# Instance normalisation over rows: all transfers moved to the gpsimd DMA queue with an unrolled schedule, running DMA semaphore counts and a relayed load signal

A Trainium2 kernel in Tile, reviewed for correctness before it was run.

## The reference

~~~python
import numpy as np
def setup_inputs():
    batch = 256
    channels = 256
    length = 4096
    return {
        "x": np.random.randn(batch, channels, length).astype(np.float32),
        "eps": np.float32(1e-5),
    }
def reference(x: np.ndarray, eps: np.float32) -> np.ndarray:
    mean = np.mean(x, axis=2, keepdims=True)
    var = np.var(x, axis=2, keepdims=True)
    return ((x - mean) / np.sqrt(var + eps)).astype(np.float32)
import numpy as _np_drawn
_drawn = setup_inputs
def setup_inputs():
    _np_drawn.random.seed(60284312)
    return _drawn()
~~~

## The kernel before

This version passed the check below.

~~~python
from contextlib import ExitStack
import concourse.bass as bass
import concourse.tile as tile
from concourse import bass_utils, mybir
from concourse._compat import with_exitstack
@with_exitstack
def kernel_body(
    ctx: ExitStack,
    tc: tile.TileContext,
    x: bass.AP,
    eps: bass.AP,
    out: bass.AP,
):
    nc = tc.nc
    fp32 = mybir.dt.float32
    AX = mybir.AxisListType
    AF = mybir.ActivationFunctionType
    ALU = mybir.AluOpType
    P = 128
    K = 4
    BUFS = 3
    Q = 3072
    x_flat = x.flatten_outer_dims()
    out_flat = out.flatten_outer_dims()
    n, d = x_flat.shape
    assert n % (P * K) == 0 and d & (d - 1) == 0
    ntiles = n // (P * K)
    x_t = x_flat.rearrange("(t p k) d -> t p k d", p=P, k=K)
    out_t = out_flat.rearrange("(t p k) d -> t p k d", p=P, k=K)
    assert ntiles == 128
    half = K // 2
    pool = ctx.enter_context(tc.tile_pool(name="pool", bufs=1))
    psum = ctx.enter_context(tc.tile_pool(name="psum", bufs=1, space=bass.MemoryType.PSUM))
    eps_tile = pool.tile([P, 1], fp32)
    junk = psum.tile([P, d], fp32)
    X = [pool.tile([P, K, d], fp32, name=f"x{s}") for s in range(BUFS)]
    mean, ss, std, rstd, nbias = (
        [pool.tile([P, K], fp32, name=f"{name}{s}") for s in range(BUFS)]
        for name in ("mean", "ss", "std", "rstd", "nbias")
    )
    loaded = [nc.alloc_semaphore(f"loaded{s}") for s in range(BUFS + 1)]
    stored = [nc.alloc_semaphore(f"stored{s}") for s in range(BUFS + 1)]
    own_v = nc.alloc_semaphore("own_v")
    own_a = nc.alloc_semaphore("own_a")
    means = nc.alloc_semaphore("means")
    stds = nc.alloc_semaphore("stds")
    scaled = nc.alloc_semaphore("scaled")
    done = [nc.alloc_semaphore(f"done{s}") for s in range(BUFS + 1)]
    ready = nc.alloc_semaphore("ready")
    def take(engine, sem, count):
        engine.wait_ge(sem, count)
        engine.sem_clear(sem)
    V, A, S = nc.vector, nc.scalar, nc.sync
    def vector_tile(s, r0=0, k=K, ld=None, dn=None):
        x = X[s]
        ld = loaded[s] if ld is None else ld
        dn = done[s] if dn is None else dn
        own = 0
        def mine(instruction):
            nonlocal own
            own += 1
            return instruction.then_inc(own_v, 1)
        if ld:
            take(V, ld, 16)
        for r in range(r0, r0 + k):
            V.tensor_scalar(
                out=x[:, r, :], in0=x[:, r, :], scalar1=1.0 / d, scalar2=None, op0=ALU.mult, op1=ALU.add,
                accum_out=mean[s][:, r : r + 1],
            ).then_inc(means, 1)
        for b in range(r0, r0 + k, 2):
            c = slice(b, b + 2)
            final = b == r0 + k - 2
            if final:
                take(V, stds, (b - r0) // 2 + 1)
            else:
                V.wait_ge(stds, (b - r0) // 2 + 1)
            mine(V.reciprocal(out=rstd[s][:, c], in_=std[s][:, c]))
            V.wait_ge(own_v, own)
            mine(V.scalar_tensor_tensor(
                out=nbias[s][:, c], in0=mean[s][:, c], scalar=-1.0 / d, in1=rstd[s][:, c], op0=ALU.mult, op1=ALU.mult
            ))
            if final:
                take(V, own_v, own)
            else:
                V.wait_ge(own_v, own)
            if final:
                V.sem_inc(scaled, 1)
            for r in range(b, b + 2):
                c = slice(r, r + 1)
                f = slice(Q, d) if r == r0 + k - 1 else slice(0, d)
                V.tensor_scalar(
                    out=x[:, r, f], in0=x[:, r, f], scalar1=rstd[s][:, c], scalar2=nbias[s][:, c],
                    op0=ALU.mult, op1=ALU.add,
                ).then_inc(dn, 1)
    def scalar_tile(s, r0=0, k=K, ld=None, dn=None):
        x = X[s]
        dn = done[s] if dn is None else dn
        last = r0 + k - 1
        own = 0
        def mine(instruction):
            nonlocal own
            own += 1
            return instruction.then_inc(own_a, 1)
        for r in range(r0, last + 1):
            c = slice(r, r + 1)
            if own:
                A.wait_ge(own_a, own)
            if r == last:
                take(A, means, k)
            else:
                A.wait_ge(means, r - r0 + 1)
            mine(A.activation(
                out=junk, in_=x[:, r, :], func=AF.Square, bias=mean[s][:, c], scale=-float(d), accum_out=ss[s][:, c]
            ))
            if (r - r0) % 2:
                c = slice(r - 1, r + 1)
                if r == last:
                    take(A, own_a, own)
                else:
                    A.wait_ge(own_a, own)
                A.activation(
                    out=std[s][:, c], in_=ss[s][:, c], func=AF.Sqrt, bias=eps_tile, scale=1.0 / d**3
                ).then_inc(stds, 1)
        c = slice(last, last + 1)
        take(A, scaled, 1)
        A.activation(
            out=x[:, last, :Q], in_=x[:, last, :Q], func=AF.Identity, bias=nbias[s][:, c], scale=rstd[s][:, c]
        ).then_inc(dn, 1)
    def rows_of(ap, t):
        if isinstance(t, int):
            return ap[t]
        first, period, count, i = t
        ap = ap[first : first + period * (count - 1) + 1 : period]
        return ap[bass.ds(i, 1)].rearrange("o p k d -> p (o k) d")
    def store(s, t):
        take(S, done[s], K + 1)
        S.dma_start(out=rows_of(out_t, t), in_=X[s][:, :, :]).then_inc(stored[s], 16)
    def load(s, t, wait=True):
        if wait:
            take(S, stored[s], 16)
        S.dma_start(out=X[s][:, :, :], in_=rows_of(x_t, t)).then_inc(loaded[s], 16)
    def half_of(h):
        return slice(h * half, (h + 1) * half)
    def second(sems, s, h):
        return sems[BUFS] if h else sems[s]
    def store_half(s, t, h):
        r = half_of(h)
        take(S, second(done, s, h), half + 1)
        S.dma_start(out=out_t[t][:, r, :], in_=X[s][:, r, :]).then_inc(second(stored, s, h), 16)
    def halves(tile_fn, s, first):
        for h in range(2):
            ld = second(loaded, s, h) if first or h == 0 else False
            tile_fn(s, h * half, half, ld, second(done, s, h))
    last = ntiles - 1
    rounds = (ntiles - 5) // BUFS
    L0 = 2
    with tc.tile_critical():
        with nc.Block() as block:
            @block.sync
            def _(sync):
                for h in range(2):
                    r = half_of(h)
                    S.dma_start(out=X[0][:, r, :], in_=x_t[0][:, r, :]).then_inc(second(loaded, 0, h), 16)
                load(1, 1, wait=False)
                store_half(0, 0, 0)
                store_half(0, 0, 1)
                load(2, 2, wait=False)
                store(1, 1)
                take(S, stored[BUFS], 16)
                load(0, 3)
                with S.Fori(0, rounds) as i:
                    for t in range(L0, L0 + BUFS):
                        store(t % BUFS, (t, BUFS, rounds, i))
                        load((t + 2) % BUFS, (t + 2, BUFS, rounds, i))
                load(last % BUFS, last)
                store((last - 2) % BUFS, last - 2)
                store((last - 1) % BUFS, last - 1)
                store_half(last % BUFS, last, 0)
                store_half(last % BUFS, last, 1)
                for s in ((last - 2) % BUFS, (last - 1) % BUFS, last % BUFS, BUFS):
                    take(S, stored[s], 16)
            @block.vector
            def _(vector):
                V.memset(eps_tile, eps / d**2).then_inc(ready, 1)
                halves(vector_tile, 0, True)
                vector_tile(1)
                with V.Fori(0, rounds) as i:
                    for j in range(BUFS):
                        vector_tile((L0 + j) % BUFS)
                vector_tile((last - 2) % BUFS)
                vector_tile((last - 1) % BUFS)
                halves(vector_tile, last % BUFS, False)
            @block.scalar
            def _(scalar):
                take(A, ready, 1)
                halves(scalar_tile, 0, True)
                scalar_tile(1)
                with A.Fori(0, rounds) as i:
                    for j in range(BUFS):
                        scalar_tile((L0 + j) % BUFS)
                scalar_tile((last - 2) % BUFS)
                scalar_tile((last - 1) % BUFS)
                halves(scalar_tile, last % BUFS, False)
_INS = ['x', 'eps']
_OUTS = [((256, 256, 4096), 'float32')]
_NUMBERS = {'eps': 9.999999747378752e-06}
def kernel(**inputs):
    import numpy as _np
    import concourse.bacc as _bacc
    import concourse.tile as _tile
    from concourse import mybir as _mybir
    from concourse.bass_utils import run_bass_kernel_spmd as _run
    nc = _bacc.Bacc("TRN2", target_bir_lowering=False, num_devices=1)
    arrays, args = {}, []
    for name in _INS:
        if name in _NUMBERS:
            args.append(_NUMBERS[name])
            continue
        a = _np.ascontiguousarray(inputs[name])
        if a.dtype.kind in "iu":
            a = a.astype(_np.int64)
        arrays[f"in_{name}_dram"] = a
        args.append(nc.dram_tensor(f"in_{name}_dram", a.shape, _mybir.dt.from_np(a.dtype), kind="ExternalInput").ap())
    for i, (shape, dtype) in enumerate(_OUTS):
        dt = _mybir.dt.from_np(_np.dtype(dtype))
        args.append(nc.dram_tensor(f"out_{i}_dram", shape, dt, kind="ExternalOutput").ap())
    with _tile.TileContext(nc) as tc:
        kernel_body(tc, *args)
    r = _run(nc, [arrays], core_ids=[0])
    got = tuple(r.results[0][f"out_{i}_dram"] for i in range(len(_OUTS)))
    return got[0]
~~~

## The change

The kernel normalises 65536 rows of 4096 floats in 128 tiles over three SBUF slots, with VectorE and ScalarE sharing the arithmetic. This version issues every load and store from gpsimd in a fully unrolled Python loop. The DMA semaphores are never cleared: `due` records how far each should have counted, and `wait` waits for that total. When a load has landed, gpsimd passes the news to VectorE with a one-count semaphore, `landed`, which VectorE can take and clear inside its runtime loop.

~~~diff
--- before.py
+++ after.py
@@ -46,23 +46,23 @@
     stds = nc.alloc_semaphore("stds")
     scaled = nc.alloc_semaphore("scaled")
     done = [nc.alloc_semaphore(f"done{s}") for s in range(BUFS + 1)]
     ready = nc.alloc_semaphore("ready")
+    landed = [nc.alloc_semaphore(f"landed{h}") for h in range(2)]
     def take(engine, sem, count):
         engine.wait_ge(sem, count)
         engine.sem_clear(sem)
-    V, A, S = nc.vector, nc.scalar, nc.sync
+    V, A, S = nc.vector, nc.scalar, nc.gpsimd
     def vector_tile(s, r0=0, k=K, ld=None, dn=None):
         x = X[s]
-        ld = loaded[s] if ld is None else ld
         dn = done[s] if dn is None else dn
         own = 0
         def mine(instruction):
             nonlocal own
             own += 1
             return instruction.then_inc(own_v, 1)
-        if ld:
-            take(V, ld, 16)
+        if ld is not False:
+            take(V, landed[0] if ld is None else ld, 1)
         for r in range(r0, r0 + k):
             V.tensor_scalar(
                 out=x[:, r, :], in0=x[:, r, :], scalar1=1.0 / d, scalar2=None, op0=ALU.mult, op1=ALU.add,
                 accum_out=mean[s][:, r : r + 1],
@@ -125,61 +125,63 @@
         take(A, scaled, 1)
         A.activation(
             out=x[:, last, :Q], in_=x[:, last, :Q], func=AF.Identity, bias=nbias[s][:, c], scale=rstd[s][:, c]
         ).then_inc(dn, 1)
-    def rows_of(ap, t):
-        if isinstance(t, int):
-            return ap[t]
-        first, period, count, i = t
-        ap = ap[first : first + period * (count - 1) + 1 : period]
-        return ap[bass.ds(i, 1)].rearrange("o p k d -> p (o k) d")
-    def store(s, t):
-        take(S, done[s], K + 1)
-        S.dma_start(out=rows_of(out_t, t), in_=X[s][:, :, :]).then_inc(stored[s], 16)
-    def load(s, t, wait=True):
-        if wait:
-            take(S, stored[s], 16)
-        S.dma_start(out=X[s][:, :, :], in_=rows_of(x_t, t)).then_inc(loaded[s], 16)
+    due = {}
+    def transfer(out, in_, sem):
+        due[sem.name] = due.get(sem.name, 0) + 16
+        S.dma_start(out=out, in_=in_).then_inc(sem, 16)
+    def wait(sem):
+        S.wait_ge(sem, due[sem.name])
     def half_of(h):
         return slice(h * half, (h + 1) * half)
     def second(sems, s, h):
         return sems[BUFS] if h else sems[s]
-    def store_half(s, t, h):
-        r = half_of(h)
-        take(S, second(done, s, h), half + 1)
-        S.dma_start(out=out_t[t][:, r, :], in_=X[s][:, r, :]).then_inc(second(stored, s, h), 16)
+    def load(t, h=None):
+        s = t % BUFS
+        r = slice(0, K) if h is None else half_of(h)
+        transfer(X[s][:, r, :], x_t[t][:, r, :], second(loaded, s, h))
+    def store(t, h=None):
+        s = t % BUFS
+        r = slice(0, K) if h is None else half_of(h)
+        take(S, second(done, s, h), (K if h is None else half) + 1)
+        transfer(out_t[t][:, r, :], X[s][:, r, :], second(stored, s, h))
+    def tell(t, h=None):
+        wait(second(loaded, t % BUFS, h))
+        S.sem_inc(landed[1] if h else landed[0], 1)
     def halves(tile_fn, s, first):
         for h in range(2):
-            ld = second(loaded, s, h) if first or h == 0 else False
+            ld = landed[h] if first or h == 0 else False
             tile_fn(s, h * half, half, ld, second(done, s, h))
     last = ntiles - 1
     rounds = (ntiles - 5) // BUFS
     L0 = 2
     with tc.tile_critical():
         with nc.Block() as block:
-            @block.sync
-            def _(sync):
-                for h in range(2):
-                    r = half_of(h)
-                    S.dma_start(out=X[0][:, r, :], in_=x_t[0][:, r, :]).then_inc(second(loaded, 0, h), 16)
-                load(1, 1, wait=False)
-                store_half(0, 0, 0)
-                store_half(0, 0, 1)
-                load(2, 2, wait=False)
-                store(1, 1)
-                take(S, stored[BUFS], 16)
-                load(0, 3)
-                with S.Fori(0, rounds) as i:
-                    for t in range(L0, L0 + BUFS):
-                        store(t % BUFS, (t, BUFS, rounds, i))
-                        load((t + 2) % BUFS, (t + 2, BUFS, rounds, i))
-                load(last % BUFS, last)
-                store((last - 2) % BUFS, last - 2)
-                store((last - 1) % BUFS, last - 1)
-                store_half(last % BUFS, last, 0)
-                store_half(last % BUFS, last, 1)
-                for s in ((last - 2) % BUFS, (last - 1) % BUFS, last % BUFS, BUFS):
-                    take(S, stored[s], 16)
+            @block.gpsimd
+            def _(gpsimd):
+                load(0, 0)
+                load(0, 1)
+                load(1)
+                load(2)
+                tell(0, 0)
+                tell(0, 1)
+                store(0, 0)
+                store(0, 1)
+                tell(1)
+                for t in range(1, ntiles - 2):
+                    store(t)
+                    wait(stored[(t - 1) % BUFS])
+                    if t == 1:
+                        wait(stored[BUFS])
+                    load(t + 2)
+                    tell(t + 1)
+                store(last - 1)
+                tell(last)
+                store(last, 0)
+                store(last, 1)
+                for s in range(BUFS + 1):
+                    wait(stored[s])
             @block.vector
             def _(vector):
                 V.memset(eps_tile, eps / d**2).then_inc(ready, 1)
                 halves(vector_tile, 0, True)
~~~

## The check

The check is the build for the chip, then a run in the instruction-level simulator with its race detector on. The run must end, and the outputs must be finite and agree with the reference within bounds. The ways it can end:

A. it passes
B. a data race: two accesses to the same memory (SBUF, PSUM or DRAM) that nothing orders, a PSUM bank conflict among them
C. a semaphore race: a wait that different increments can meet, or an increment or clear that is not ordered with a wait and can change what the wait sees
D. deadlock or hang: instructions wait on each other for ever, whether the build finds the cycle, the simulator stops, or the run times out
E. NaN or inf turns up in an output or on the way
F. wrong values: finite, but they differ from the reference by more than the check allows
G. a read of memory that was never written or still holds another tile's data, or an access out of bounds
H. the build refuses the kernel: no space, an operand or instruction that the hardware rules do not allow, or a check of the builder such as low-precision accumulation
I. the chip stops the program with an error

## The review, before the run

**Load to compute.** `tell` does `wait(second(loaded, t % BUFS, h))` and then `S.sem_inc(landed...)`. VectorE does `take(V, landed[0] if ld is None else ld, 1)` before its first read. ScalarE reaches the rows only through `means`, after VectorE. At `tell(t + 1)`, `due` for that slot ends exactly at load t+1, because load t+4 is not yet issued. The wait therefore cannot be met by another transfer.

**Losing a count on `landed[0]`.** This place deserves the least trust: a second increment before VectorE's clear would be wiped, and VectorE would wait for ever.
- Each `tell(t + 1)` follows `store(t)` in gpsimd order.
- `store(t)` takes `done` at 5, four of which VectorE posts after its clear for tile t. The clear therefore precedes the next increment.
- At the start, `tell(0, 0)` and `tell(0, 1)` go to different semaphores, and `tell(1)` follows both half stores.
- At the end, `store(last - 1)` precedes `tell(last)`.

**Number of signals.** `landed[0]` is raised for tiles 0 (first half) and 1 to 127, 128 times in all. VectorE takes it for tile 0, tile 1, 41 × 3 tiles in `Fori` (2 to 124), then 125, 126 and the first half of 127: also 128. `landed[1]` is raised once and taken once. The second half of tile 127 passes `False`, which is safe because `tell(last)` waited for the whole tile.

**`done`.** A full tile gets four VectorE increments and one ScalarE increment, and `K + 1` is 5. A half gets two and one, and `half + 1` is 3. Each clear by gpsimd precedes the `tell` that lets the slot's next user start, so no increment can meet an unordered clear. `done[3]` is used for tiles 0 and 127 only.

**Slot reuse.** `load(t + 2)` writes slot (t-1) mod 3 after `wait(stored[(t - 1) % BUFS])`. For t = 1, `wait(stored[BUFS])` also covers the second half of tile 0. The store itself waited for both engines through `done`. The first loads touch disjoint regions.

**`stored` totals.** Only one store per semaphore is ever outstanding. The loop waits for stores 0 to 124, and the final loop covers 125 (slot 2), 126 (slot 0), and 127 (slot 1 and the extra semaphore, total 32). The largest count is about 43 × 16 = 688.

**Deadlock.** gpsimd waits for tile t only after it has sent `tell(t)`. VectorE and ScalarE wait on nothing from a later tile. No cycle appears.

**Issuing engine.** The transfers are plain fp32 copies over 128 partitions, allowed from gpsimd. The Trainium skill (DMA: Bandwidth & Descriptors) says all 16 engines post to the semaphore on that path, so multiples of 16 are right. Rows are contiguous runs of up to 64 KiB, so descriptors are few and the scratch ring is not under pressure. VectorE's two-port modes may delay descriptor generation, which the Trainium skill (SBUF) treats as a stall, not a fault.

**Space and numerics.** X takes 192 KiB per partition, with a few small tiles, as before; PSUM use is unchanged. The arithmetic is untouched, including the in-place scaling by `1.0 / d`. Index forms `x_t[t][:, r, :]` cover every row once.

**Residual doubt.** `due[sem.name]` relies on the handle having a `name`. A build rule peculiar to gpsimd transfers of this size could also object. `sem_inc` and `sem_clear` were already used on other engines.

Chances: A 83%, B 2%, C 4%, D 4%, E 0.5%, F 1%, G 1%, H 4%, I 0.5%.

Forecast: A

## The result

The version passed the check. It also gave the right result on a Trainium2 chip.

## An earlier try

An earlier version of this change failed with a semaphore race:

~~~text
SemaphoreRace: Pool (I-93) increments semaphore 118:landed from 0 to 1 but is not ordered after DVE (I-997), which cleared it: on hardware the increment may land before that and be discarded.
~~~

From that version to this one:

~~~diff
--- before.py
+++ after.py
@@ -47,7 +47,7 @@
     scaled = nc.alloc_semaphore("scaled")
     done = [nc.alloc_semaphore(f"done{s}") for s in range(BUFS + 1)]
     ready = nc.alloc_semaphore("ready")
-    landed = nc.alloc_semaphore("landed")
+    landed = [nc.alloc_semaphore(f"landed{h}") for h in range(2)]
     def take(engine, sem, count):
         engine.wait_ge(sem, count)
         engine.sem_clear(sem)
@@ -61,7 +61,7 @@
             own += 1
             return instruction.then_inc(own_v, 1)
         if ld is not False:
-            take(V, landed, 1)
+            take(V, landed[0] if ld is None else ld, 1)
         for r in range(r0, r0 + k):
             V.tensor_scalar(
                 out=x[:, r, :], in0=x[:, r, :], scalar1=1.0 / d, scalar2=None, op0=ALU.mult, op1=ALU.add,
@@ -147,10 +147,10 @@
         transfer(out_t[t][:, r, :], X[s][:, r, :], second(stored, s, h))
     def tell(t, h=None):
         wait(second(loaded, t % BUFS, h))
-        S.sem_inc(landed, 1)
+        S.sem_inc(landed[1] if h else landed[0], 1)
     def halves(tile_fn, s, first):
         for h in range(2):
-            ld = second(loaded, s, h) if first or h == 0 else False
+            ld = landed[h] if first or h == 0 else False
             tile_fn(s, h * half, half, ld, second(done, s, h))
     last = ntiles - 1
     rounds = (ntiles - 5) // BUFS
~~~

## Why

**The signal from gpsimd to VectorE.** This is the riskiest place, because `landed` is new, and is raised by one engine and cleared by another. `take` waits and then runs `engine.sem_clear(sem)`, so every later increment must be ordered after that clear. An increment that is not so ordered may be thrown away.

The earlier try shows the slip. It had one semaphore, and `tell(0, 0)` and `tell(0, 1)` stand next to each other in the gpsimd block. Between their two increments there is only a wait on a load, and a load says nothing about VectorE. The tool reported an increment "from 0 to 1" that "is not ordered after DVE (I-997), which cleared it". In that run the clear did come first, so the value was right. What was missing was anything that forced it. By code order, these are the only two tells with no wait on VectorE's work between them.

With the other timing (not run), both increments would land before the first clear, and the clear would erase both. VectorE would then stand at its second `take`, in the second half of tile 0. Its holder, `tell(0, 1)`, is already behind gpsimd. gpsimd itself, later in its own code, would stand at `store(0, 1)`, waiting for `done` counts that VectorE has yet to post.

The fix is `S.sem_inc(landed[1] if h else landed[0], 1)`, with `ld = landed[h]` on the taking side. `landed[1]` is raised once and taken once, so no increment follows its clear.

**Every other reuse of `landed[0]`.** `tell(1)` comes after `store(0, 0)`, which takes `done[0]` at 3. Two of those counts come from VectorE instructions placed after its clear. In the loop, `tell(t + 1)` follows `store(t)`, which takes `done` at 5, four of them from VectorE. `tell(last)` follows `store(last - 1)`. In the loop, moving `tell(t + 1)` ahead of `store(t)` would reopen the race (not run).

**Signals and takes.** gpsimd raises `landed[0]` 128 times: the first half of tile 0, then tiles 1 to 127. VectorE takes it 128 times: 1 + 1 + 41 × 3 + 1 + 1 + 1. The second half of tile 127 passes `False`. That is sound because `tell(last)` waits for the whole tile.

**Running DMA totals.** `due` stands for just the transfer meant only if no newer transfer on that semaphore has been issued when its total is read; otherwise the wait would cover the newer one too. At `tell(t + 1)` the newest load is `load(t + 2)`, in another slot. At `wait(stored[(t - 1) % BUFS])` the newest store is of tile t, in another slot. These semaphores are never cleared, so they carry no clear race. A runtime loop on gpsimd would not suit this scheme as written, since `due` is a Python total fixed at build. The unrolled `for t in range(1, ntiles - 2)` makes it work.

**Slot reuse.** `load(t + 2)` overwrites the slot of tile t-1 after the wait for that tile's store. For t = 1, `wait(stored[BUFS])` adds the second half of tile 0. Without that line, gpsimd would issue the load of tile 3 without having waited for the second half store (not run).

**`done`.** gpsimd clears it in `store`. The next increment of that semaphore belongs to a later tile, whose arithmetic starts only after a later `tell`, so it is ordered after the clear.

The evidence does not settle whether the lost increment would really occur on a chip in the earlier version, nor whether the gpsimd queue is faster or slower.

## On a chip

A simulator pass leaves open how the gpsimd queue behaves in time: the Trainium skill (SBUF — State Buffer) says its descriptor generation can stall while VectorE holds the shared port pair in a two-port mode. The reported Trainium2 run gave the right result, so the values held there, but no timing is shown.

## The review in hindsight

The forecast was right. The deciding step was the section on "Losing a count on `landed[0]`", which named the place deserving least trust and then closed it case by case. Its line "`tell(0, 0)` and `tell(0, 1)` go to different semaphores" is exactly the difference between this version and the earlier try that failed. Its other lines show that each further `tell` follows a store that had to wait for VectorE.

The review described the danger as an increment coming before the clear and being wiped, with a hang as the result. The detector rejects the pair sooner: in the earlier try the increment came after the clear by luck and was still reported, because nothing ordered it.

The residual doubts about `sem.name` and a build rule for gpsimd transfers were settled by the run.

## What to carry to other kernels

When one engine raises a semaphore and another waits and clears it, find for every increment that is meant to come after a clear the chain by which the raiser learns that the clear has happened. A correct value in one run is not such a chain; the detector asks for order. Look first at prologues and split tiles, where two signals may stand next to each other although the steady loop separates them. One cure is to give such signals separate semaphores and check each of those in the same way; another is to put between them a wait on work that the consumer does after its clear.
